# A change to a kernel

A Trainium2 kernel in raw Bass. Each change is traced through the code before it is run; then its result is given, and at the end why.

## The inputs

From the reference program:

~~~python
D_MODEL = 1024
BATCH = 1
SEQ = 512
DEPTH = 2
N_MIXERS = 2
N_LAYERS_A = (DEPTH + 1) // 2
N_LAYERS_B = DEPTH // 2
EPS = 1e-6
N_MOD = 6
MLA_HEADS = 16
Q_LORA = 512
KV_LORA = 256
QK_NOPE = 64
QK_ROPE = 32
V_HEAD = 64
ROPE_THETA = 10000.0
Q_BLOCK = 128
MASK_VALUE = -1e30
GDN_HEADS = 8
GDN_DK = 128
GDN_DV = 128
CONV_K = 4
CHUNK = 64
D_FF = 2816
N_EXPERTS = 8
TOP_K = 2
D_FF_EXPERT = 1408
MLA_IN = Q_LORA + KV_LORA + QK_ROPE
GDN_QKV = 2 * GDN_HEADS * GDN_DK + GDN_HEADS * GDN_DV
GDN_IN = GDN_QKV + GDN_HEADS * GDN_DV + 2 * GDN_HEADS
DEPTH_2 = 1
HEAD_DIM = 64
N_BRANCHES = 4
BRANCH_WIDTH = 256
RWKV_HEADS = 4
RWKV_WIDTH = RWKV_HEADS * HEAD_DIM
RWKV_DECAY_RANK = 64
RWKV_ICL_RANK = 64
RWKV_GATE_RANK = 128
RWKV_DECAY_SCALE = 0.606531
RWKV_LN_EPS = 64e-5
RWKV_COLS = 3 * RWKV_WIDTH + RWKV_DECAY_RANK + RWKV_ICL_RANK + RWKV_GATE_RANK
DIL_PATTERNS = ((128, 1), (512, 4), (2048, 16))
DIL_GROUPS = 3
DIL_HEADS_PER_GROUP = 4
DIL_QKV = DIL_HEADS * HEAD_DIM
def setup_inputs(seed=0):
    out = dict(first_inputs(seed))
    for name, value in second_inputs(seed + 1).items():
        if name != "x":
            out[name + "_2"] = value
    return out
def setup_inputs(seed=0):
    import zlib
    import numpy as np
    out = dict(_drawn_inputs(seed))
    spreads = {}
    factors = {'mla_q_norm': 6.69}
    for name, (base, spread) in spreads.items():
        noise = np.random.default_rng([zlib.crc32(name.encode()), seed]).standard_normal(out[name].shape)
        drawn = base * np.exp(spread * noise) if base else spread * noise
        out[name] = __import__('jax').numpy.asarray(drawn.astype(out[name].dtype))
    for name, factor in factors.items():
        out[name] = (out[name] * factor).astype(out[name].dtype)
    return out
~~~

## The kernel

This version passes the check below. Parts that the changes do not touch are left out, as marked.

~~~python
import math
from contextlib import ExitStack
import numpy as np
import concourse.bass as bass
from concourse import mybir
F32 = mybir.dt.float32
F32R = mybir.dt.float32r
I32 = mybir.dt.int32
ALU = mybir.AluOpType
ACT = mybir.ActivationFunctionType
AX = mybir.AxisListType.X
S = 512
P = 128
NEG = -1e30
FE = 1408
# ... lines 16 to 20 left out
def pieces(K, M, wide=2):
    out, off = [], 0
    KB, MB = K // P, M // P
    for m0 in range(0, MB, wide):
        mw = min(wide, MB - m0)
        most = 16 // max(mw, 2)
        step = -(-KB // -(-KB // most))
# ... lines 28 to 35 left out
    for _, k0, kc, m0, mw in pieces(K, M, wide):
# ... lines 37 to 49 left out
def tables():
# ... lines 51 to 53 left out
    sl = slopes(12).reshape(3, 4)
    for g, (win, d) in enumerate(DIL):
# ... lines 56 to 122 left out
def weights(a):
# ... lines 124 to 139 left out
    for e in range(2):
        sl = slice(e * FE, (e + 1) * FE)
# ... lines 142 to 159 left out
    for e in range(2):
        sl = slice(e * FE, (e + 1) * FE)
# ... lines 162 to 181 left out
NST = 3
FIRST = 8
# ... lines 184 to 187 left out
MUL, ADD, SUB, MAX, MIN = ALU.mult, ALU.add, ALU.subtract, ALU.max, ALU.min
# ... lines 189 to 195 left out
        for _ in range(n):
# ... lines 197 to 249 left out
class Sem:
    def __init__(self, nc, name, known, core):
        self.h, self.name, self.core = nc.alloc_semaphore("s_" + name), name, core
        self.n, self.at, self.known, self.joined = 0, {}, known.get(name), 0
    def up(self, *events, by=1):
        self.n += by
        for e in events:
            self.at[(self.core.side, e) if self.core.side else e] = self.n
        return self.h, by
    def find(self, event):
        keys = [(self.core.side, event), event] if self.core.side else [event]
# ... lines 261 to 264 left out
        if not self.core.side and (1, event) in self.at:
# ... lines 266 to 274 left out
    def now(self):
        return self, self.n
class Seq:
    def __init__(self, eng):
        self.do, self.seen = eng, {}
    def wait_ge(self, *marks):
        for sem, value in marks:
            if value > self.seen.get(sem.name, 0):
                self.do.wait_ge(sem.h, value)
                self.seen[sem.name] = value
def tt(e, out, x, y, op):
    return e.do.tensor_tensor(out, x, y, op)
# ... lines 287 to 290 left out
def act(e, out, x, f, **kw):
    return e.do.activation(out, x, f, **kw)
def free(use):
    return "free", use
class Space:
    pass
class Norm:
    def __init__(self, key, src, n, rs, gain, shift, dst, ring, src_ok, rs_ok, gain_ok=(), dst_ok=(), ring_ok=()):
        self.key, self.src, self.n, self.rs, self.gain, self.shift, self.dst, self.ring = key, src, n, rs, gain, shift, dst, ring
        self.src_ok, self.rs_ok, self.gain_ok, self.dst_ok, self.ring_ok = src_ok, rs_ok, gain_ok, dst_ok, ring_ok
class Core:
    def __init__(self, nc, d, items=None, stop=99):
# ... lines 303 to 306 left out
        self.side = 0
        self.P, self.A, self.V, self.G = (self.sem(n) for n in ("matmuls", "scalar", "vector", "pool"))
        self.L = [self.sem(f"load{i}") for i in range(NST)]
        self.E = [self.sem(f"first{i}") for i in range(FIRST - NST)]
        self.M = [self.sem(f"more{at}") for _, _, tiles in MORE.values() for at in tiles]
# ... lines 312 to 321 left out
        self.use = {}
# ... lines 323 to 325 left out
    def sem(self, name):
        s = Sem(self.nc, name, self.known, self)
        self.sems.append(s)
        return s
    def at(self, name, shape, tile, dt=F32):
        return self.nc.alloc_sbuf_tensor_at(name, shape, dt, offset=BASE_SBUF + -(-int(tile * TILE) // 32) * 32)
    def memory(self):
        nc = self.nc
        self.ps = [nc.psum_tensor(f"ps{i}", [P, 512], F32).__enter__() for i in range(8)]
# ... lines 335 to 340 left out
        self.mod = [small[:, o + 48 * i:o + 48 * i + 48] for i in range(2)]
# ... lines 342 to 345 left out
        self.prm, o = {}, 0
# ... lines 347 to 354 left out
        early = self.at("first", [P, FIRST - NST, 2048], 46)
# ... lines 356 to 360 left out
        self.sq = self.at("sq", [P, 512], 44)[:, :]
# ... lines 362 to 365 left out
    def take(self, use, at=None):
        if at is None:
            at = self.rot[self.turn % len(self.rot)]
            self.turn += 1
        before, self.prev[at], self.use[self.side, use] = self.prev[at], use, at
        marks = [s(free(before)) for s in (self.A, self.V) if s.has(free(before))] if before else []
        assert marks or not before or self.A.known is None, (use, before)
        return self.ps[at], marks
    def bank(self, use):
        at = self.side, use
        return self.ps[self.use.get(at, self.known.get("use", {}).get(at, 0))]
    def banks(self, order):
        self.rot, self.turn = list(order), 0
    def size(self, i):
        name, n, _ = self.list[i]
        _, k0, kc, m0, mw = self.parts[name][n]
        return k0, kc, m0, mw
    def sync_load(self, upto):
        s = self.s
        while self.sent < min(upto, len(self.list)):
# ... lines 386 to 395 left out
            elif i >= FIRST and self.opens[self.slot[i]] == "gu0_0":
                s.wait_ge(self.P(("wo", 0)))
# ... lines 398 to 406 left out
        for i, (name, n, _) in enumerate(self.list):
# ... lines 408 to 431 left out
    def raw(self, name, n):
        i = self.place[name, n]
        _, kc, _, mw = self.size(i)
        return i, self.stage(i)[:, 0:kc * mw * P].rearrange("p (k m) -> p k m", k=kc)
    def after(self, i):
        return next((j for j in range(i + 1, min(i + NST, len(self.list))) if not self.list[j][2]), None)
    def cut(self, i, half):
        _, kc, _, mw = self.size(i)
# ... lines 440 to 458 left out
    def act_ahead(self, name, n, more=True, halves=4):
        for j, half in list(self.due("a", name, n, more))[:halves]:
            self.made["a"].add((j, half))
            self.act_split(j, half)
    def dve_ahead(self, name, n, more=True, halves=4):
        for j, half in list(self.due("v", name, n, more))[:halves]:
            self.made["v"].add((j, half))
            self.dve_split(j, half)
    def halved(self, i):
        _, kc, _, mw = self.size(i)
# ... lines 469 to 471 left out
    def pe_gemm(self, key, name, ids, X, ok, at=(None, None), lead=1):
        p = self.p
        Xh, Xl = X
        KB = WSHAPE[name][0] // P
# ... lines 476 to 518 left out
    def mm(self, out, lhsT, rhs, start=True, stop=True):
        return self.p.do.matmul(out, lhsT, rhs, start=start, stop=stop, skip_group_check=True)
    def tr(self, out, in_, ident=None):
        return self.p.do.transpose(out, in_, self.c("ident") if ident is None else ident)
    def ada_sum(self, i, n):
        return self.begun[n] if (i, n) in self.early else self.part[n % 2]
    def dve_ada(self, i, n):
        v, V = self.v, self.V
# ... lines 527 to 532 left out
        for kk in range(1, 8):
# ... lines 534 to 536 left out
            stt(v, r, w[:, kk, :], self.cond[:, kk:kk + 1], r, MUL, ADD).then_inc(*V.up(*([("raw", k), ("part", i, n)] if kk == 7 else [])))
        yield
    def mod_bank(self, i, c):
        use = ("mod", i, c)
        if (0, use) not in self.use:
# ... lines 542 to 547 left out
        ps = self.mod_bank(i, c)
# ... lines 549 to 556 left out
        ps = self.mod_bank(i, c)
# ... lines 558 to 563 left out
    def dve_mod(self, i, c, n=None):
        v, cols = self.v, slice(8 * c, 8 * c + 8)
        for o in range(4):
            v.wait_ge(self.P(("ada", i, 4 * c + o)))
        use = ("mod", i, c)
        tt(v, self.mod[i][:, cols], self.bank(use)[:, 0:8], self.prm[f"ab{i}"][:, cols], ADD).then_inc(*self.V.up(use, free(use)))
    def dve_gain(self, key, i, which, norm):
        v = self.v
        o = (i * 2 + (which > 0)) * 8
        dst = self.col[:, o:o + 8]
        v.wait_ge(self.V(("mod", i, which)), self.V(("mod", i, which + 1)))
        stt(v, dst, self.mod[i][:, 8 * which + 8:8 * which + 16], 1.0, self.prm[norm], ADD, MUL).then_inc(*self.V.up((key, "gain")))
# ... lines 576 to 583 left out
    def act_rstd(self, use, D, eps, dst, event, *marks, bias=None):
        a, A = self.a, self.A
        a.wait_ge(self.P(use), *marks)
        act(a, dst, self.bank(use)[:, :], ACT.Ln, bias=self.c(eps), scale=1.0 / D).then_inc(*A.up(free(use)))
        a.wait_ge(A.now())
        kw = {} if bias is None else {"bias": bias}
        act(a, dst, dst, ACT.Exp, scale=-0.5, **kw).then_inc(*A.up(event))
    def pe_total(self, use, src, mark, ones=None, more=None):
        ps, vacant = self.take(use)
        ones = self.c("ones") if ones is None else ones
        self.p.wait_ge(mark, *vacant)
        z = self.mm(ps[:, :], ones, src, True, more is None)
        if more:
            self.p.wait_ge(more[1])
            z = self.mm(ps[:, :], ones, more[0], False, True)
# ... lines 599 to 601 left out
    def dve_norm(self, N, after=None):
        v, V = self.v, self.V
        def low(m):
            r, _ = self.ring_of(N, m)
            h, l = (t[:, m, :] for t in N.dst)
# ... lines 607 to 614 left out
        for m in range(N.n):
# ... lines 616 to 618 left out
            if m:
                low(m - 1)
        low(N.n - 1)
    def act_norm(self, N, after=None):
        a, A = self.a, self.A
        for m in range(N.n):
            r, _ = self.ring_of(N, m)
            h = N.dst[0][:, m, :]
# ... lines 627 to 629 left out
            else:
                act(a, h, r, ACT.Identity, bias=N.shift[:, m:m + 1]).then_inc(*A.up((N.key, "h", m)))
# ... lines 632 to 642 left out
    def act_high(self, key, dst, n, src, *marks):
        self.a.wait_ge(*marks)
        act(self.a, dst[0][:, n, :], src, ACT.Copy).then_inc(*self.A.up((key, "h", n)))
    def dve_low(self, key, dst, n, src, *marks, done=()):
        self.v.wait_ge(self.A((key, "h", n)), *marks)
        tt(self.v, dst[1][:, n, :], src, dst[0][:, n, :].bitcast(F32), SUB).then_inc(*self.V.up((key, "l", n), *done))
    def dve_add(self, key, m, src, g, mark, done=(), i=0, which=0):
        v, V = self.v, self.V
        v.wait_ge(mark, V(("mod", i, which)), V.now())
        stt(v, self.x[:, m, :], src, g[:, m:m + 1], self.x[:, m, :], MUL, ADD).then_inc(*V.up((key, "x", m), *done))
    def dve_sum(self, key, m, ring):
        v, V = self.v, self.V
# ... lines 655 to 657 left out
        tt(v, self.sq, self.sq, ring[m % len(ring)], ADD).then_inc(*V.up((key, "t", m)))
    def act_square(self, key, m, ring, scale, *marks):
        a = self.a
        dst = ring[m % len(ring)] if m else self.sq
        a.wait_ge(self.V((key, "x", m)), *marks)
        if m > len(ring):
            a.wait_ge(self.V((key, "t", m - len(ring))))
        act(a, dst, self.x[:, m, :], ACT.Square, scale=scale).then_inc(*self.A.up((key, "q", m)))
class Mla:
    def mla(self):
# ... lines 668 to 675 stand in the diff
        L.q, L.k = [q[:, i, :] for i in range(4)], [k[:, i, :] for i in range(4)]
        L.kr, L.tab = self.at("krope", [96, 512], 88)[:, :], self.at("tab", [P, 512], 89)[:, :]
        t, b, pt = self.at("tmp", [P, 4, 512], 90), self.at("prob", [P, 5, 512], 94), self.at("probt", [P, 4, 512], 99)
        L.tmp, L.sl, L.pt = [t[:, i, :] for i in range(4)], [b[:, i, :] for i in range(5)], [pt[:, i, :] for i in range(4)]
        L.rs, L.rq = L.sl[0], L.pt[0]
        L.XE = tuple(self.at(n, [P, 2, 512], o, F32R) for n, o in (("xkhi", 95), ("xklo", 97)))
        L.cols = [self.spare[:, 8 * i:8 * i + 8] for i in range(6)]
        L.scale = 96.0 ** -0.5
        sums = [t[:, s] for t in (L.tmp[0], L.tmp[1]) for s in (slice(0, 256), slice(256, 512))] + self.part
        self.early = {(0, n) for n in (0, 1, 3, 4, 6, 7)}
        self.begun = dict(zip((0, 1, 3, 4, 6, 7), sums))
        L.raw_ok = lambda m: self.V(("win", "raw", m))
# ... lines 688 to 701 stand in the diff
        return [(h, i) for h in range(16) for i in range(4)]
    def mla_project(self, L, g):
        yield from self.pe_gemm(("q", g), "wq", [g], L.X, self.normed("nq"), (5, 6))
        yield from self.pe_gemm(("k", g), f"wk{g}", [0], L.XK, self.normed("nk2"), (5, 6))
    def mla_pe(self, L):
        p, P_, A, V = self.p, self.P, self.A, self.V
# ... lines 708 to 711 left out
        ps, vacant = self.take("sqx")
        for m in range(8):
            p.wait_ge(A(("sqx", m)), *vacant)
            self.mm(ps[:, :], self.c("ones"), L.tmp[2 + m % 2], m == 0, m == 7).then_inc(*P_.up(("sqx", m), *(["sqx"] if m == 7 else [])))
        for n in (3, 4, 5, 6, 7):
            (self.pe_ada_raw if n == 5 else self.pe_ada)(0, n)
        for step, _ in enumerate(self.pe_gemm("win", "win", (2, 0, 1, 3), L.X, self.normed("n1"))):
            if step == 23:
                self.pe_total("sumk", L.tmp[1], V(("win", "sum", 5)))
        self.pe_total("sumq", L.tmp[0], V(("win", "sum", 3)))
        p.wait_ge(self.Dc("cst"))
# ... lines 723 to 729 stand in the diff
            h, i = units[n]
            w, k = (i + 1) * P, h % 4
            ps, vacant = self.take(("s", n))
            p.wait_ge(*vacant, A(("qe", h)), V(("qe", h)), A(("ke", h)), V("turned"))
            self.mm(ps[:, 0:w], L.q[k][:, i * P:(i + 1) * P], L.k[k][:, 0:w]).then_inc(*P_.up(("s", n)))
        def turn(n):
            w = (units[n][1] + 1) * P
            ps, vacant = self.take(("t", n))
            p.wait_ge(*vacant, A(("e", n)))
            for c in range(0, w, P):
                z = self.tr(ps[:, c:c + P], L.sl[n % 5][:, c:c + P])
# ... lines 741 to 774 stand in the diff
        a, A, P_, V = self.a, self.A, self.P, self.V
        (c0, c1), (h0, h1), (k0, k1) = self.heads
        n, w = self.prm_all.shape[1], self.cst_all.shape[1]
# ... lines 778 to 785 left out
        for m in range(8):
            if m >= 2:
                a.wait_ge(P_(("sqx", m - 2)))
            act(a, L.tmp[2 + m % 2], self.x[:, m, :], ACT.Square).then_inc(*A.up(("sqx", m)))
        a.do.dma_start(self.sq.bitcast(I32), self.d["pos"]).then_inc(*self.Do.up("pos", by=16))
# ... lines 791 to 793 left out
        self.act_ahead("win", 2, True, 2)
        self.act_norm(L.n1, lambda m: self.act_ahead("win", 2) if m == 0 else None)
        a.do.dma_start(L.tab, self.d["tab"][0]).then_inc(*self.Dt[0].up("tab", by=16))
        for pos, n in enumerate((2, 0, 1, 3)):
            self.act_ahead("win", n)
            if pos == 1:
                self.act_rstd("sumk", 256, "e6", L.rs, "rsk", V(("n1", "l", 7)))
                self.act_norm(L.nk)
                self.act_ahead("win", 1)
# ... lines 803 to 809 stand in the diff
                self.pinned = None
                self.pin("natural_log_exp_and_others")
        self.act_rstd("sumq", 512, "e6", L.rq, "rsq")
        a.wait_ge(self.Dc("cst"), self.Dp("prm"))
        def heads(n):
            self.act_ahead("wv", n)
# ... lines 816 to 826 stand in the diff
            if g >= 2:
                a.wait_ge(P_(("s", 8 * (g - 2) + 7)))
            for h in range(2):
                k = (2 * g + h) % 4
                act(a, L.q[k][0:64, :], self.bank(use)[64 * h:64 * h + 64, :], ACT.Copy).then_inc(*A.up(("qe", 2 * g + h), *([free(use)] if h else [])))
        def keys(g):
            use = (("k", g), 0)
            a.wait_ge(P_(use))
# ... lines 835 to 857 stand in the diff
                a.wait_ge(P_(("t", u)))
# ... lines 859 to 884 stand in the diff
        v.wait_ge(self.Do("pos"))
        v.do.tensor_copy(ang, self.sq.bitcast(I32)).then_inc(*V.up("posread"))
        v.wait_ge(V.now())
# ... lines 888 to 904 left out
        ts(v, L.cs[:, 1, :], ang, lim, -lim, MIN, MAX).then_inc(*V.up())
# ... lines 906 to 911 left out
        ts(v, L.cs[:, 0, :], ang, -lim, None, MAX).then_inc(*V.up("angles"))
    def mla_dve(self, L):
        v, V, P_, A = self.v, self.V, self.P, self.A
        cos, sin = L.cs[:, 0, :], L.cs[:, 1, :]
# ... lines 916 to 919 left out
        self.dve_ahead("win", 2, True, 1)
# ... lines 921 to 924 left out
        self.dve_ahead("win", 2, True, 1)
        self.dve_norm(L.n1, lambda m: self.dve_ahead("win", 2) if m == 0 else None)
        v.wait_ge(self.Dp("prm"), self.Dc("cst"))
        for pos, n in enumerate((2, 0, 1, 3)):
            self.dve_ahead("win", n)
            if pos == 1:
                self.dve_norm(L.nk)
                self.rope_angles(L, lambda: self.dve_ahead("win", 1))
            if pos == 2:
                v.wait_ge(A("sin"))
                ts(v, sin, sin, self.c("sgn"), None, MUL).then_inc(*V.up("rope"))
            for m in range(2 * n, min(2 * n + 2, 7)):
# ... lines 937 to 943 stand in the diff
                        tt(v, s, s, r, ADD).then_inc(*V.up(("win", "sum", m)))
                else:
                    b, r, r2 = self.bank(use), L.tmp[2], L.tmp[3]
                    v.wait_ge(V.now())
                    tt(v, r[0:32, :], b[0:32, :], cos[0:32, :], MUL).then_inc(*V.up())
                    tt(v, r2[0:32, :], b[32:64, :], sin[32:64, :], MUL).then_inc(*V.up(free(use)))
                    v.wait_ge(V.now())
                    tt(v, L.kr[64:96, :], r[0:32, :], r2[0:32, :], ADD).then_inc(*V.up("krope"))
# ... lines 952 to 958 stand in the diff
        def queries(g):
            use, r, r2 = (("q", g), 2 * g + 1), L.tmp[0], L.tmp[1]
# ... lines 961 to 967 left out
            for h in range(2):
                s = slice(32 * h, 32 * h + 32)
                tt(v, L.q[(2 * g + h) % 4][64:96, :], r[s, :], r2[s, :], ADD).then_inc(*V.up(("qe", 2 * g + h)))
        units = self.mla_units()
# ... lines 972 to 983 stand in the diff
            if n < 64:
                w = (units[n][1] + 1) * P
                c, sl = L.cols[n % 6], L.sl[n % 5]
# ... lines 987 to 1017 stand in the diff
                self.dve_add("wo", m, self.bank(("wo", m))[:, :], self.mod[0][:, 16:24], P_(("wo", m)), [free(("wo", m))], 0, 2)
                if m:
                    self.dve_sum("wo", m - 1, L.tmp[0:2])
class Ffn:
    def ffn_space(self):
        L = Space()
        L.X = tuple(self.at(n, [P, 8, 512], o, F32R) for n, o in (("fxhi", 46), ("fxlo", 54)))
        L.H = tuple(self.at(n, [P, 11, 512], o, F32R) for n, o in (("fhhi", 62), ("fhlo", 73)))
        L.acc = self.at("facc", [P, 8, 512], 84)
        t = self.at("ftmp", [P, 6, 512], 92)
        L.tmp = [t[:, i, :] for i in range(6)]
        L.rs = self.at("frs", [P, 512], 98)[:, :]
        return L
    def ffn_pe(self, L, layer, between=None, start=None):
        V = self.V
# ... lines 1033 to 1045 left out
    def ffn_act(self, L, layer, end, between=None, scaled=False):
        a, A, P_, V = self.a, self.A, self.P, self.V
        for e in range(2):
            k = f"gu{layer}_{e}"
            for j in range(11):
# ... lines 1051 to 1066 left out
                self.act_high((layer, e), L.H, j, r2, V((layer, "u", e, j)))
# ... lines 1068 to 1077 left out
    def ffn_dve(self, L, layer, end, between=None, scaled=None):
        v, V, P_, A = self.v, self.V, self.P, self.A
# ... lines 1080 to 1120 left out
        L = self.ffn_space()
        tmp, mark = L.tmp, list(self.fence)
        L.n = Norm("n2", lambda m: self.x[:, m, :], 8, L.rs, self.gain(0, 3), self.mod[0][:, 24:32], L.X, tmp,
                   lambda m: [self.V(("wo", "x", m))], [self.A("rs2")], [self.V(("n2", "gain"))], mark, mark)
# ... lines 1125 to 1178 left out
        L = Space()
        L.X = tuple(self.at(n, [P, 8, 512], o, F32R) for n, o in (("lxhi", 62), ("lxlo", 70)))
        L.H = tuple(self.at(n, [P, 11, 512], o, F32R) for n, o in (("lhhi", 46), ("lhlo", 78)))
        L.acc = self.at("lacc", [P, 8, 512], 89)
        t = self.at("ltmp", [P, 6, 512], 97)
        L.tmp = [t[:, i, :] for i in range(6)]
        L.rs = self.at("lrs", [P, 512], 57)[:, :]
        L.n = Space()
        L.n.key = "n6"
        return L
    def act_scaled(self, L, m):
        self.a.wait_ge(self.V(("w2", "x", m)), self.P(("wo2", 7)))
        act(self.a, L.X[0][:, m, :], self.x[:, m, :], ACT.Copy, scale=self.prm["fpre"][:, m:m + 1]).then_inc(*self.A.up(("n6", "h", m)))
# ... lines 1192 to 1195 left out
        L = self.last
# ... lines 1197 to 1202 left out
        ps, vacant = self.take("xtotal2")
# ... lines 1204 to 1207 left out
        self.ffn_pe(L, 2, start=start)
        self.pe_total("f2sum", self.sq, self.V(("f2", "t", 6)), more=(L.tmp[1], self.A(("f2", "q", 7))))
    def ffn2_act(self, L):
        a, A, V = self.a, self.A, self.V
        self.act_rstd("xtotal2", 1024, "e6", L.rs, "rs6")
        self.pin("silu_and_others")
        def end(m):
            dst = L.tmp[m % 2] if m else self.sq
# ... lines 1216 to 1218 left out
            act(a, dst, L.acc[:, m, :], ACT.Square).then_inc(*A.up(("f2", "q", m)))
        self.ffn_act(L, 2, end, scaled=True)
        self.act_rstd("f2sum", 1024, "e6", self.bank("f2sum")[:, :], "rs7")
    def ffn2_dve(self, L):
        v, V, A = self.v, self.V, self.A
# ... lines 1224 to 1226 left out
        self.ffn_dve(L, 2, end, scaled=(L.rs, A("rs6")))
        v.wait_ge(A("rs7"))
        for m in range(8):
            y, own = L.acc[:, m, :], m in (2, 5, 7)
            dst = self.bank(("dn2_1", m))[:, :] if own else y
            stt(v, dst, y, self.prm["fpost"][:, m:m + 1], self.bank("f2sum")[:, :], MUL, MUL).then_inc(*V.up(("f2", "n", m)))
            if own:
                v.wait_ge(V.now())
                tt(v, self.x[:, m, :], self.x[:, m, :], dst, ADD).then_inc(*V.up(("f2", "x", m)))
# ... lines 1236 to 1240 left out
class Gdn:
    LEVELS = (2, 4, 8, 16, 32, 64)
    def gdn(self):
        L = Space()
        L.X = tuple(self.at(n, [P, 8, 512], o, F32R) for n, o in (("gxhi", 46), ("gxlo", 54)))
        L.qkv, L.sz = self.at("qkv", [P, 24, 512], 62), self.at("gz", [P, 8, 512], 86)
        t = self.at("gtmp", [P, 6, 512], 94)
        L.tmp = [t[:, i, :] for i in range(6)]
        pad = self.at("gpad", [P, 3, 516], 100)
        L.pad = [pad[:, i, :] for i in range(3)]
        sm = self.at("gsmall", [P, 448], 100 + 3 * 516 / 512)
        L.small = sm[:, 0:384].rearrange("p (a n) -> p a n", a=12)
        L.ba = sm[:, 384:448].rearrange("p (c n) -> p c n", c=4)
        L.sm = lambda i: L.small[:, i, :]
        L.s3 = lambda i: L.small[:, i, :].rearrange("p (c h) -> p c h", c=4)
        L.of = lambda i, h: L.s3(i)[:, :, h:h + 1].broadcast_to([P, 4, P])
        L.rs = L.tmp[0]
        mark = list(self.fence)
        L.n = Norm("n3", lambda m: self.x[:, m, :], 8, L.rs, self.gain(1, 0), self.mod[1][:, 0:8], L.X, L.tmp[1:6],
                   lambda m: [self.V(("f0", "x", m))], [self.A("rs3")], [self.V(("n3", "gain"))], mark, mark)
# ... lines 1261 to 1266 left out
        wide, low = self.at("gwide", [P, 16, 512], 46), self.at("glow", [P, 16, 512], 20)
        more = self.at("gmore", [P, 9, 512], 94)
        slots = [t[:, i, :] for t in (wide, low, more) for i in range(t.shape[1])]
        slots = slots[0:40]
        L.lane = [slots[4 * i:4 * i + 4] for i in range(4)]
        L.ak, L.at = slots[20:24] + slots[16:20], slots[28:32] + slots[24:28]
        L.state = slots[32:36]
        L.X = tuple(self.at(n, [P, 8, 512], o, F32R) for n, o in (("gyhi", 62), ("gylo", 70)))
# ... lines 1275 to 1277 left out
        L.rounds = self.gdn_rounds()
# ... lines 1279 to 1288 left out
    def gdn_in_pe(self, L):
        p, P_, A = self.p, self.P, self.A
        self.pe_total("xs3", self.sq, self.V(("f0", "t", 6)), more=self.last_square)
        for k, _ in enumerate(self.pe_gemm("gin", "gin", range(16), L.X, self.normed("n3"), lead=2)):
            if k in (95, 143, 191, 239):
                self.pe_ada(1, 6 + k // 48 + (k > 94))
        for _ in self.pe_gemm("gba", "gba", [0], L.X, self.normed("n3")):
            pass
        ps, vacant = self.take("bat")
# ... lines 1298 to 1304 left out
        self.mm(ps[:, 32:64], self.c("ones"), L.sm(1)).then_inc(*P_.up("gsum"))
    def gdn_in_act(self, L):
# ... lines 1307 to 1336 left out
        act(a, L.sm(2), L.sm(2), ACT.Exp).then_inc(*A.up())
        a.wait_ge(A.now())
        act(a, L.sm(2), L.sm(2), ACT.Ln, bias=1.0).then_inc(*A.up("softplus"))
        act(a, L.sm(10)[:, 0:8], self.prm["alog"], ACT.Exp).then_inc(*A.up("alog"))
        act(a, L.s3(0), L.ba[:, :, 0:8], ACT.Exp, scale=-1.0).then_inc(*A.up("beta"))
        a.wait_ge(V("ksc"))
        act(a, L.sm(4), L.sm(4), ACT.Exp).then_inc(*A.up("ksc"))
        act(a, L.small[:, 5:7, :], L.small[:, 2:4, :], ACT.Exp).then_inc(*A.up("dec"))
    def gdn_in_dve(self, L):
# ... lines 1346 to 1384 left out
        v.do.reciprocal(L.sm(0), L.sm(0)).then_inc(*V.up("beta"))
# ... lines 1386 to 1406 left out
    def gdn_ada(self, L):
        done, n = {}, 0
# ... lines 1409 to 1414 left out
    def gdn_pe(self, L):
        p, P_, A, V, G = self.p, self.P, self.A, self.V, self.G
        done = self.gdn_ada(L)
        tri, ident, ones = self.c("tri"), self.c("ident"), self.c("ones")
        p.wait_ge(*self.fence)
        for r, live in enumerate(L.rounds):
# ... lines 1421 to 1423 left out
            for h, st in live:
# ... lines 1425 to 1440 left out
                elif st == 2:
# ... lines 1442 to 1445 left out
                    p.wait_ge(G(("qn", h)))
# ... lines 1447 to 1528 left out
    def gdn_act(self, L):
# ... lines 1530 to 1534 left out
        for r, live in enumerate(L.rounds):
# ... lines 1536 to 1538 left out
            for h, st in live:
                A0, A1, A2, A3 = L.lane[h % 4]
                qF, kF, vF = L.qkv[:, h, :], L.qkv[:, 8 + h, :], L.qkv[:, 16 + h, :]
                if st == 24:
                    rs = ss[:, h * 4:h * 4 + 4]
                    a.wait_ge(A(("ss", h, 3)))
                    act(a, rs, rs, ACT.Ln, bias=self.c("e6"), scale=1.0 / 128).then_inc(*A.up())
                    a.wait_ge(A.now())
                    act(a, rs, rs, ACT.Exp, scale=-0.5).then_inc(*A.up(("go", "rs", h)))
                elif st == 25:
                    a.wait_ge(A(("go", "rs", h)))
                    for c in range(4):
                        U = vF[:, c * P:(c + 1) * P]
                        act(a, U, U, ACT.Copy, scale=ss[:, h * 4 + c:h * 4 + c + 1]).then_inc(*A.up(*([("go", "o", h)] if c == 3 else [])))
# ... lines 1553 to 1557 left out
                if st == 0:
# ... lines 1559 to 1561 left out
                    act(a, A1, qF, ACT.Square).then_inc(*A.up(("gq", h)))
                    act(a, A2, kF, ACT.Square).then_inc(*A.up(("gk", h)))
                elif st == 1:
# ... lines 1565 to 1567 left out
                    act(a, A2, A2, ACT.Exp).then_inc(*A.up(("dt", h)))
                    a.wait_ge(P_(("bg", h)))
                    act(a, A0, self.bank(("bg", h))[:, :], ACT.Exp).then_inc(*A.up(("eg", h), free(("bg", h))))
# ... lines 1571 to 1584 left out
                elif 17 <= st < 24:
# ... lines 1586 to 1592 left out
                    act(a, state[:, 384:512], U, ACT.Square, accum_out=ss[:, h * 4 + c:h * 4 + c + 1]).then_inc(*A.up(("ss", h, c)))
    def gdn_dve(self, L):
        v, V, P_, A, G = self.v, self.V, self.P, self.A, self.G
        c3 = lambda ap: ap.rearrange("p (c i) -> p c i", c=4)
        done = self.gdn_ada(L)
# ... lines 1598 to 1600 left out
        more = modulation()
# ... lines 1602 to 1663 left out
    def gdn_pool(self, L):
# ... lines 1665 to 1669 left out
        for live in L.rounds:
            for h, st in live:
# ... lines 1672 to 1674 left out
                if st == 1:
                    g.wait_ge(A(("rq", h)))
                    tt(g, qF, qF, A3, MUL).then_inc(*G.up(("qn", h)))
# ... lines 1678 to 1749 left out
class Moe:
# ... lines 1751 to 1970 left out
    def route_sync(self, L):
        s = self.s
        for half in range(2):
            cols = slice(512 * half, 512 * half + 512)
# ... lines 1975 to 2110 left out
    def experts_act(self, L, tiles):
# ... lines 2112 to 2134 left out
        for r in range(8):
# ... lines 2136 to 2157 left out
            for m in range(2):
# ... lines 2159 to 2166 left out
                for t in range(n):
                    use, k = ("dn", r, m, t), L.y[r, m, t]
                    dst, y = L.out[k % 4], self.Dy[k % 4]
# ... lines 2170 to 2317 left out
class Branches:
# ... lines 2319 to 2409 left out
    def units_pe(self, U, between=None):
# ... lines 2411 to 2417 left out
        def turn(n):
            W = U.width(n)
# ... lines 2420 to 2456 left out
    def units_act(self, U, emit=None, between=None):
        a, A, V = self.a, self.A, self.V
        for n in range(U.N + U.ahead + 1):
            if n < U.N:
                c, sl, W = U.cols[n % 4], U.sl[n % len(U.sl)], U.width(n)
# ... lines 2462 to 2469 left out
    def units_dve(self, U, emit, fill=None):
        v, V, P_, A = self.v, self.V, self.P, self.A
        for n in range(U.N + U.ahead + 1):
            if n < U.N:
                segs, _ = U.units[n]
                c, sl, o = U.cols[n % 4], U.sl[n % len(U.sl)], 0
# ... lines 2476 to 2710 left out
    def diff_dve(self, L, D):
# ... lines 2712 to 2740 left out
        more = taps()
        def emit(n):
            h, i, mp = D.U.of[n]
            use, rl, dst = ("dif", "o", n), D.U.cols[n % 4][:, 6:7], D.O[:, i, h * 64:h * 64 + 64]
# ... lines 2745 to 2820 left out
    def merge_pe(self, L, M):
        p, P_ = self.p, self.P
        p.wait_ge(*self.fence)
        for m in range(8):
            for h in range(2):
                k = self.place["wb", 2 * m + h]
                hi, lo, wt = self.halved(k)
                for j in range(2):
                    n, cs = 2 * h + j, slice(j * P, (j + 1) * P)
# ... lines 2830 to 2915 left out
class Rwkv:
# ... lines 2917 to 2955 left out
    def rwkv_in_pe(self, L, R):
# ... lines 2957 to 2965 left out
        for m in range(2):
            cs = slice(m * P, (m + 1) * P)
# ... lines 2968 to 3006 left out
    def rwkv_in_act(self, L, R):
# ... lines 3008 to 3027 left out
        for m in range(2):
# ... lines 3029 to 3043 left out
            for n in range(4):
                use = ("tm", m, n)
                a.wait_ge(P_(use))
                act(a, R.tm[:, n, :, m * P:(m + 1) * P], self.bank(use)[:, :].rearrange("p (i f) -> p i f", i=4), ACT.Copy,
                    scale=-1.0 if n == 1 else 1.0).then_inc(*A.up(free(use)))
# ... lines 3049 to 3304 left out
    def rwkv_scan_dve(self, L, R):
# ... lines 3306 to 3312 left out
        for c in range(8):
# ... lines 3314 to 3338 left out
            if c % 2:
                O, mean, var = four(R.U[:, i, :]), R.mu[:, i, 0, :], R.mu[:, i, 1, :]
# ... lines 3341 to 3357 left out
    def rwkv_scan_pool(self, R):
# ... lines 3359 to 3362 left out
        for i in range(4):
            O, b = R.U[:, i, :], four(R.sn[:, i, :])
# ... lines 3365 to 3421 left out
~~~

## The check

Each version is built for the chip and then run in the instruction-level simulator with its race detector on. The run must end, and the outputs must be finite and agree with the reference within bounds. A version can fail by a data race, a semaphore race, a deadlock, NaN or inf, wrong values, a read of memory that it has not written, or a refusal by the build. The simulator fills memory that was never written with NaN and refuses most reads of bytes that still belong to an earlier tile.

## Change 1, to the kernel above

~~~diff
--- before.py
+++ after.py
@@ -668,8 +668,12 @@
         L = Space()
         L.X = tuple(self.at(n, [P, 8, 512], o, F32R) for n, o in (("xhi", 46), ("xlo", 54)))
         L.XK = tuple(t[:, 4:6, :] for t in L.X)
-        L.V, L.O = self.at("mlav", [P, 4, 1024], 62), self.at("mlao", [P, 4, 1024], 70)
-        L.raw = L.O[:, :, :].rearrange("p a b -> p (a b)").rearrange("p (m n) -> p m n", n=512)
+        L.V = self.at("mlav", [P, 4, 8, 192], 62)
+        ot = self.at("mlao", [P, 4, 512], 74)
+        early = [self.at(n, [P, 2, 512], o) for n, o in (("mlaoa", 52), ("mlaob", 60))]
+        L.OT = [early[i % 2][:, i // 2, :] for i in range(4)] + [ot[:, i, :] for i in range(4)]
+        low = self.at("mlaraw", [P, 4, 512], 84)
+        L.raw = [low[:, i, :] for i in range(4)] + [ot[:, i, :] for i in range(4)]
         L.cs = self.at("rope", [P, 2, 512], 78)
         L.q = [self.at("mlaq", [96, 4, 512], 80)[:, i, :] for i in range(1)]
         q, k = self.at("mlaqh", [96, 4, 512], 80), self.at("mlakh", [96, 4, 512], 84)
@@ -688,14 +692,15 @@
         L.n1 = Norm("n1", lambda m: self.x[:, m, :], 8, L.rs, self.gain(0, 0), self.mod[0][:, 0:8], L.X, L.tmp,
                     lambda m: [self.Dx("x")], [self.A("rs1")], [self.V(("n1", "gain"))],
                     (), [self.P(("sqx", 7))])
-        L.nq = Norm("nq", lambda m: L.raw[:, m, :], 4, L.rq, self.prm["qn"], None, L.X, L.tmp,
+        L.nq = Norm("nq", lambda m: L.raw[m], 4, L.rq, self.prm["qn"], None, L.X, L.tmp,
                     lambda m: [L.raw_ok(m)], [self.A("rsq")], (), [self.P(("win", 6))], [self.V("krope"), self.P("sumq")])
-        L.nk = Norm("nk", lambda m: L.raw[:, 4 + m, :], 2, L.rs, self.prm["kvn"], None, L.XE, [L.raw[:, 6, :], L.raw[:, 7, :]],
+        L.nk = Norm("nk", lambda m: L.raw[4 + m], 2, L.rs, self.prm["kvn"], None, L.XE, [L.raw[6], L.raw[7]],
                     lambda m: [L.raw_ok(4 + m)], [self.A("rsk")])
         self.banks(range(7))
         self.mla_pe(L)
         self.mla_act(L)
         self.mla_dve(L)
+        self.mla_pool(L)
         self.fence = [s.now() for s in (self.P, self.A, self.V, self.G)]
         self.x_ok = [self.V(("wo", "x", 7))]
     def mla_units(self):
@@ -723,7 +728,7 @@
         self.pe_gemm_tok("wv", "wv", range(4), L.XE, self.normed("nk"))
         for _ in self.mla_project(L, 0):
             pass
-        self.banks(range(5))
+        self.banks(range(3))
         units = self.mla_units()
         more = None
         def scores(n):
@@ -741,34 +746,30 @@
             z.then_inc(*P_.up(("t", n)))
         def values(n):
             h, i = units[n]
-            ps, vacant = self.take(("o", n))
-            p.wait_ge(*vacant, A(free(("t", n))), A(("v", h // 4, 3)))
+            if i == 0:
+                _, vacant = self.take(("oh", h), at=3 + h % 2)
+                p.wait_ge(*vacant)
+            ps, side = self.bank(("oh", h)), slice(64 * (h % 2), 64 * (h % 2) + 128)
+            p.wait_ge(A(free(("t", n))), A(("v", h // 4, 3)), self.G("ones"))
             for j in range(i + 1):
-                z = self.mm(ps[:, 0:64], L.pt[n % 4][:, j * P:(j + 1) * P], L.V[:, j, h * 64:h * 64 + 64], j == 0, j == i)
+                z = self.mm(ps[:, i * P:(i + 1) * P], L.V[:, j, h // 2, side], L.pt[n % 4][:, j * P:(j + 1) * P], j == 0, j == i)
             z.then_inc(*P_.up(("o", n)))
         for n in range(64 + 4):
-            if n % 8 == 0 and n < 56:
-                more = self.mla_project(L, n // 8 + 1)
-            step = more if n % 8 and n < 64 else iter(())
+            if n % 8 == 0:
+                more = self.mla_project(L, n // 8 + 1) if n < 56 else iter(())
             if n < 64:
                 scores(n)
-            next(step, None)
+            if n % 8 in (1, 2, 3, 4):
+                next(more, None)
             if 3 <= n < 67:
                 turn(n - 3)
-            next(step, None)
+            if n % 8 in (1, 2, 3, 4, 5, 6):
+                next(more, None)
             if n > 3:
                 values(n - 4)
-            next(step, None)
             if n >= 8 and (n - 8) % 4 == 0 and (n - 8) // 4 < 12:
                 self.pe_ada(0, 8 + (n - 8) // 4)
         self.banks(range(7))
-        for m in range(8):
-            ps, vacant = self.take(("ot", m))
-            p.wait_ge(*vacant)
-            for i in range(4):
-                p.wait_ge(A(free(("o", 4 * (2 * m + 1) + i))))
-                z = self.tr(ps[:, i * P:(i + 1) * P], L.O[:, i, m * P:(m + 1) * P])
-            z.then_inc(*P_.up(("ot", m)))
         for _ in self.pe_gemm("wo", "wo", range(4), L.X, lambda q: [V(("ot", "l", q))]):
             pass
     def mla_act(self, L):
@@ -803,7 +804,7 @@
             for m in range(2 * n, min(2 * n + 2, 6)):
                 r = (L.tmp[0], L.pt[1], L.pt[2], L.pt[3], L.tmp[1], L.tmp[2])[m]
                 a.wait_ge(V(("win", "raw", m)), V(("n1", "l", 7)))
-                act(a, r, L.raw[:, m, :], ACT.Square).then_inc(*A.up(("win", "sq", m)))
+                act(a, r, L.raw[m], ACT.Square).then_inc(*A.up(("win", "sq", m)))
             if pos == 1:
                 a.wait_ge(V("angles"))
                 act(a, L.cs[:, :, :], L.cs[:, :, :], ACT.Sin).then_inc(*A.up("sin"))
@@ -816,11 +817,12 @@
             for t in range(4):
                 use = ("wv", n, t)
                 a.wait_ge(P_(use))
-                act(a, L.V[:, t, 256 * n:256 * n + 256], self.bank(use)[:, 0:256], ACT.Copy).then_inc(*A.up(free(use), ("v", n, t)))
+                dst = L.V[:, t, 2 * n:2 * n + 2, :].rearrange("p g (s c) -> p g s c", c=64)[:, :, 0:3:2, :]
+                act(a, dst, self.bank(use)[:, 0:256].rearrange("p (g s c) -> p g s c", g=2, s=2), ACT.Copy).then_inc(*A.up(free(use), ("v", n, t)))
         self.act_ahead("wv", 0)
         self.act_norm(L.nq, heads)
         for m in range(2):
-            self.act_high("nk2", L.XK, m, L.raw[:, 6 + m, :], P_(("win", 6)))
+            self.act_high("nk2", L.XK, m, L.raw[6 + m], P_(("win", 6)))
         def queries(g):
             use = (("q", g), 2 * g)
             a.wait_ge(P_(use))
@@ -835,23 +837,21 @@
             for h in range(2):
                 k = (2 * g + h) % 4
                 act(a, L.k[k][0:64, :], self.bank(use)[64 * h:64 * h + 64, :], ACT.Copy).then_inc(*A.up(("ke", 2 * g + h), *([free(use)] if h else [])))
+        def share(h, cs):
+            top, low = slice(64 * (h % 2), 64 * (h % 2) + 64), slice(64 - 64 * (h % 2), 128 - 64 * (h % 2))
+            r = L.tmp[2][top, cs]
+            a.wait_ge(P_(("o", 4 * h + (cs.stop - 1) // P)), *([V(("od", h - 2))] if h > 1 else [V(("nq", "l", 3))]))
+            act(a, r, self.bank(("oh", h))[low, cs], ACT.Ln).then_inc(*A.up())
+            a.wait_ge(A.now())
+            act(a, r, r, ACT.Exp, scale=-1.0).then_inc(*A.up(("share", h, cs.stop)))
         units = self.mla_units()
         self.act_ahead("wq", 0)
         queries(0)
         self.act_ahead("wk0", 0)
         keys(0)
+        self.act_ahead("wq", 1, False)
         for n in range(64 + 4):
             g = n // 8 + 1
-            if n < 64:
-                w = (units[n][1] + 1) * P
-                c, sl = L.cols[n % 6], L.sl[n % 5]
-                a.wait_ge(V(("nm", n)))
-                act(a, sl[:, 0:w], sl[:, 0:w], ACT.Exp, bias=c[:, 5:6], scale=L.scale, accum_out=c[:, 4:5]).then_inc(*A.up(("e", n)))
-            if n % 8 == 2 and g < 8:
-                self.act_ahead("wq", g, False)
-                self.act_ahead(f"wk{g}", 0, False)
-            if n % 8 == 4 and g < 8:
-                keys(g)
             if 3 <= n < 67:
                 u = n - 3
                 w = (units[u][1] + 1) * P
@@ -859,26 +859,43 @@
                 if u >= 4:
                     a.wait_ge(P_(("o", u - 4)))
                 act(a, L.pt[u % 4][:, 0:w], self.bank(("t", u))[:, 0:w], ACT.Copy).then_inc(*A.up(free(("t", u))))
-            if n % 8 == 3 and g < 8:
+            if n < 64:
+                w = (units[n][1] + 1) * P
+                sl = L.sl[n % 5]
+                a.wait_ge(V(("nm", n)))
+                act(a, sl[:, 0:w], sl[:, 0:w], ACT.Exp, bias=L.cols[n % 6][:, 5:6], scale=L.scale).then_inc(*A.up(("e", n)))
+            if n % 8 == 4 and g < 8:
+                self.act_ahead(f"wk{g}", 0, False)
                 queries(g)
+            if n % 8 == 6 and g < 8:
+                keys(g)
             if n > 3:
-                u = n - 4
-                h, i = units[u]
-                a.wait_ge(P_(("o", u)), V(("rl", u)))
-                if u < 4:
-                    a.wait_ge(V(("nk", "l", 1)))
-                act(a, L.O[:, i, h * 64:h * 64 + 64], self.bank(("o", u))[:, 0:64], ACT.Copy, scale=L.cols[u % 6][:, 6:7]).then_inc(*A.up(free(("o", u))))
+                h, i = units[n - 4]
+                if h == 15:
+                    share(h, slice(i * P, (i + 1) * P))
+                elif i == 3:
+                    share(h, slice(0, 512))
             if n % 8 == 7 and g < 7:
                 self.act_ahead("wq", g + 1, False)
-        for m in range(8):
-            if m == 0:
-                a.wait_ge(P_(("o", 63)))
-            self.act_high("ot", L.X, m, self.bank(("ot", m))[:, :], P_(("ot", m)))
+            if 56 <= n < 63:
+                self.across_act(L, n - 56)
+            if n in (61, 63):
+                self.act_ahead("wo", 0, n == 63)
+        self.across_act(L, 7)
         for n in range(4):
             self.act_ahead("wo", n)
             for m in (2 * n, 2 * n + 1):
                 self.act_square("wo", m, L.tmp[0:2], 1.0, *([V("posread")] if m == 0 else []))
         self.last_square = L.tmp[1], A(("wo", "q", 7))
+    def across_act(self, L, m):
+        marks = [self.V(("od", 2 * m)), self.V(("od", 2 * m + 1)), self.P((("k", 7), 0))]
+        if m > 5:
+            marks.append(self.V(("ot", "l", m - 6)))
+        self.act_high("ot", L.X, m, L.OT[m], *marks)
+    def mla_pool(self, L):
+        g = self.g
+        g.wait_ge(self.V(("mod", 0, 1)))
+        g.do.memset(L.V[:, :, :, 64:128], 1.0).then_inc(*self.G.up("ones"))
     def rope_angles(self, L, between):
         v, V, A = self.v, self.V, self.A
         ang, turns = L.pt[2], L.pt[3]
@@ -937,7 +954,7 @@
                 use = ("win", m)
                 v.wait_ge(P_(use))
                 if m < 6:
-                    v.do.tensor_copy(L.raw[:, m, :], self.bank(use)[:, :]).then_inc(*V.up(free(use), ("win", "raw", m)))
+                    v.do.tensor_copy(L.raw[m], self.bank(use)[:, :]).then_inc(*V.up(free(use), ("win", "raw", m)))
                     if m not in (0, 4):
                         r, s = (None, L.pt[1], L.pt[2], L.pt[3], None, L.tmp[2])[m], L.tmp[0 if m < 4 else 1]
                         v.wait_ge(A(("win", "sq", 0 if m < 4 else 4)), A(("win", "sq", m)), V.now())
@@ -952,7 +969,7 @@
         self.dve_ahead("wv", 0)
         self.dve_norm(L.nq, lambda m: self.dve_ahead("wv", m))
         for m in range(2):
-            self.dve_low("nk2", L.XK, m, L.raw[:, 6 + m, :])
+            self.dve_low("nk2", L.XK, m, L.raw[6 + m])
         v.wait_ge(V("krope"))
         for k in range(4):
             v.do.tensor_copy(L.k[k][64:96, :], L.kr[64:96, :]).then_inc(*V.up("turned"))
@@ -972,12 +989,18 @@
         self.dve_ahead("wq", 0)
         queries(0)
         self.dve_ahead("wk0", 0)
+        self.dve_ahead("wq", 1, False)
         v.wait_ge(self.Dt[0]("tab"))
         def modulation():
             for n in range(8, 20):
                 yield from self.dve_ada(0, n)
                 if n % 4 == 0 and n > 8:
                     self.dve_mod(0, n // 4 - 1)
+        def weigh(h, cs, *events):
+            top = slice(64 * (h % 2), 64 * (h % 2) + 64)
+            b = self.bank(("oh", h))
+            v.wait_ge(A(("share", h, cs.stop)))
+            tt(v, L.OT[h // 2][top, cs], b[top, cs], L.tmp[2][top, cs], MUL).then_inc(*V.up(*events))
         more = modulation()
         for n in range(64 + 4):
             g = n // 8 + 1
@@ -987,31 +1010,32 @@
                 v.wait_ge(P_(("s", n)))
                 if n >= 5:
                     v.wait_ge(P_(("t", n - 5)))
-                if n >= 6:
-                    v.wait_ge(A(free(("o", n - 6))))
                 v.do.tensor_tensor_reduce(sl[:, 0:w], self.bank(("s", n))[:, 0:w], L.tab[:, 512 - w:512], 1.0, NEG, ADD, MAX, c[:, 0:1]).then_inc(
                     *V.up(free(("s", n))))
                 v.wait_ge(V.now())
                 ts(v, c[:, 5:6], c[:, 0:1], -L.scale, None, MUL).then_inc(*V.up(("nm", n)))
-            if n % 8 == 2 and g < 8:
-                self.dve_ahead("wq", g, False)
+            if n % 8 == 4 and g < 8:
                 self.dve_ahead(f"wk{g}", 0, False)
-            if n % 8 == 3 and g < 8:
                 queries(g)
             if n > 3:
-                c = L.cols[(n - 4) % 6]
-                v.wait_ge(A(("e", n - 4)))
-                v.do.reciprocal(c[:, 6:7], c[:, 4:5]).then_inc(*V.up(("rl", n - 4)))
+                h, i = units[n - 4]
+                if h == 15:
+                    weigh(h, slice(i * P, (i + 1) * P), *([("od", h), free(("oh", h))] if i == 3 else []))
+                elif i == 3:
+                    weigh(h, slice(0, 512), ("od", h), free(("oh", h)))
             if n % 8 == 7 and g < 7:
                 self.dve_ahead("wq", g + 1, False)
             if n > 1:
                 next(more, None)
+            if 56 <= n < 63:
+                self.dve_low("ot", L.X, n - 56, L.OT[n - 56])
+            if n in (61, 63):
+                self.dve_ahead("wo", 0, n == 63)
         for _ in more:
             pass
         self.dve_mod(0, 4)
         self.dve_gain("n2", 0, 3, "nf0")
-        for m in range(8):
-            self.dve_low("ot", L.X, m, self.bank(("ot", m))[:, :], P_(("ot", m)), done=[free(("ot", m))])
+        self.dve_low("ot", L.X, 7, L.OT[7])
         for n in range(4):
             self.dve_ahead("wo", n)
             for m in (2 * n, 2 * n + 1):
~~~

### Trace

**Step 1. Hunks in order.**
- `Mla` space: `L.V` becomes [P,4,8,192] at 62. `L.OT` is `mlaoa` at 52, `mlaob` at 60 and `mlao` at 74. `L.raw` becomes a list over `mlaraw` at 84 and `mlao` at 74.
- Norms: `nq` and `nk` use the list. `self.mla_pool(L)` is added.
- PE: rotation shrinks from 5 banks to 3. `("oh", h)` goes in bank 3 + h%2. `values` writes transposed output with V as stationary. The projection is stepped at other trips, and the closing transposes go.
- ACT: V copy is strided, `share` is new, exp loses `accum_out`, and transposed-probability copies move before exp. `across_act` and early `wo` halves are added.
- Pool: memset of ones, event `ones`.
- DVE: `weigh` replaces the reciprocal, the wait on `free(("o", n - 6))` goes, and `dve_low("ot", ...)` moves into the loop.

**Step 2. Space.** `L.V` has 4·8·192 = 6144 floats, 12 tiles, so 62 to 74. `mlao` takes 74 to 78, rope 78 to 80, q 80 to 84 and k 84 to 88. `mlaraw` shares 84 to 88 with k. The early output tiles lie on X tiles 6 and 7. Nothing goes above the existing `probt` range, so the questions concern aliases.

**Step 3. raw against k.** Does "turned" overwrite raw 0..3 while it is needed? DVE writes `L.k[k][64:96, :]` after `dve_norm(L.nq)`, whose lows wait for ACT's highs, and those wait for the DVE instructions that read raw. ACT's square readers were awaited through `A(("win", "sq", m))`. ACT writes rows 0:64 only after `P((("k", g), 0))`; that projection follows the q projection, which waits on `self.normed("nq")`. The raw readers precede it. `raw[6]` and `raw[7]` become OT[6] and OT[7], first written at head 12, long after `nk2`.

**Step 4. Ones.** The first-load buffer is 5·2048 floats at 46, ending at 66, so it overlaps `L.V`. The memset waits on `V(("mod", 0, 1))`. That DVE instruction waits on `P(("ada", 0, 4..7))`, with `mod 0` covering the earlier four by the printed waits; the consuming lines are partly omitted. ACT fills segments 0 and 2 of each 192 through `0:3:2`, while Pool fills segment 1. PE waits on `self.G("ones")` before reading. Pool touches SBUF only, which is legal.

**Step 5. Matmul arithmetic.** For even h the stationary slice is 0:128: V in rows 0..63 and ones in 64..127. For odd h it is 64:192, with sums in rows 0..63 and V in 64..127. `low` and `top` match both cases. `pt` holds keys by queries, so the output is features by queries, and head h lands in half h%2 of OT[h//2]. That is the layout the old transposes produced. Each query block i starts its own group at j==0. As the Trainium skill's "PSUM — Partial Sum Buffer" states, that clears bits and not data. Blocks finish one after another, so sums in the earlier columns survive.

**Step 6. Projection trips.** The `gin` marker 239 fits one yield per output block and K block, 32·8 = 256. A `wq` piece then has 2·4 yields and `wk` has 2, ten in all. The new loop gives 4·2 + 2 = 10 calls in trips 1..6. Q ends in trip 4 and k in trip 6, exactly where ACT reads `queries` and `keys`. The yield's exact place is omitted; by count nothing is lost.

**Step 7. Rotation over three banks.** The order is s(n-1), t(n-4), s(n), t(n-3). s(n) reuses the bank of t(n-5), freed by ACT in trip n-2. t(n-3) reuses the bank of s(n-1), freed by DVE in trip n-1. No cycle appears. `oh(h+2)` is taken in trip 4h+12, while `weigh(h)` is in trip 4h+7.

**Step 8. Removed wait on cols.** DVE at n rewrites `cols[n % 6]`, last read by exp n-6. It waits on `P(("t", n - 5))`, which waited on `A(("e", n - 5))`, later on ACT than exp n-6. The dropped wait is replaced.

**Step 9. Output tiles against X.** `across_act` 6 writes tile 52, OT[0], and waits on `("ot", "l", 0)`. `across_act` 7 writes tile 53, which is OT[2] and not OT[1], while the mark names `("ot", "l", 1)`. Is low 2 covered? It is issued in DVE trip 58, and `V(("od", 15))`, which is also awaited, comes from trip 67 on the same counter. X[1][6] and X[1][7] lie on OT[1] and OT[3]; their readers are earlier DVE lows and ACT highs 1 and 3, before the awaited highs. For the shared scratch, `tmp[2]` has one half per parity, guarded by `V(("od", h - 2))`.

**Step 10. Who else touches an oh bank while it is read?** For h < 15, `share` and `weigh` start after block i == 3, and PE has moved to the other bank, so there is no overlap. Head 15 differs: `if h == 15: share(h, slice(i * P, (i + 1) * P))`. Its bank is 3 + 1 = 4.

ACT trip 64 issues the copy of t(61), which raises `free(("t", 61))`. It then waits on `P(("o", 60))` and runs Ln over bank 4, columns 0:128. PE trip 65 runs `turn(62)` and then `values(61)`: here i == 1, so no take, and the only waits are `A(free(("t", n)))`, the V copy and `ones`. The first was raised before the Ln. `values(61)` writes bank 4, columns 128:256, all partitions.

Could `turn(62)` hold PE back? It needs `A(("e", 62))`, from ACT trip 62, and the bank of s(63), freed by DVE in trip 63. Neither follows the Ln. So the Ln's read and the matmul's write in one bank have no order between them, and both become ready around the same moment. The same repeats for blocks 1 and 2 (values 62 and 63). DVE's `weigh` of block 0 also reads bank 4 with nothing holding back `values(62)`.

**Step 11. Do disjoint columns excuse it?** The skill's "PSUM — Partial Sum Buffer" says two engines on one bank and one 32-partition quadrant collide even at different columns, reads included, and asks for guards by bank. The Ln reads rows 0..63 for odd h and the matmul writes all four quadrants, so the quadrants meet.

**Step 12. Remaining place.** DVE's low for m = 0..6 in trips 56..62 waits on ACT in the same trip, which waits on k 7 from trip 54 and older `od` events; no loop forms. The early `wo` halves depend on omitted load lines, which are not judged.

**Step 13. Weighing.** The layout, counts and aliases hold. The one fault found is bank 4 in head 15: ACT and DVE read finished blocks while PE writes later ones, with no semaphore between. The forecast is a PSUM bank conflict reported as a race. The doubt left is whether the detector compares banks or only bytes.

Verdict before the run: it fails with a data race (chance of passing: 27 in 100).

### Result

The version failed with a data race.

~~~text
PsumBankConflict: PSUM bank conflict (core 0): PE WRITE(ps4) and the earlier Activation READ(ps4) both use PSUM bank 4, partitions 0-31, and nothing orders them: the earlier instruction is Activation instruction #310 and engine PE is only synchronized with Activation instructions through #309.
Prior Instruction I-2245 : ACT Activation wait:S[s_matmuls]>=264 out=[dt.float32@tmp_302_set+132096:[[2048, 64], [1, 128]]] in=[dt.float32@ps4_set:[[512, 64], [1, 128]], 0, 1, 0] func=ActivationFunctionType.Ln  update:S[s_scalar]++1
Current Instruction I-1474 :  PE Matmult wait:S[s_scalar]>=301 out=[dt.float32@ps4_set+128:[[512, 128], [1, 128]]] in=[dt.float32@probt_304_set+512:[[2048, 128], [1, 128]], dt.float32@mlav_291_set+1408:[[6144, 128], [1, 128]]] start_tensor_calc=True stop_tensor_calc=False tile_size=(128, 128) tile_position=(0, 0) 
~~~

## Trying a fix

Step 10 found this fault. Activation #310 is head 15's Ln on ps4; matmul I-1474 writes `ps4_set+128`, block 1, waiting only for `s_scalar` 301. Reading bank 4 only after block 3 supplies the order without extra PE waits; the `weigh` split carries the same slip.

~~~diff
--- before.py
+++ after.py
@@ -872,7 +872,5 @@
             if n > 3:
                 h, i = units[n - 4]
-                if h == 15:
-                    share(h, slice(i * P, (i + 1) * P))
-                elif i == 3:
+                if i == 3:
                     share(h, slice(0, 512))
             if n % 8 == 7 and g < 7:
@@ -1020,7 +1018,5 @@
             if n > 3:
                 h, i = units[n - 4]
-                if h == 15:
-                    weigh(h, slice(i * P, (i + 1) * P), *([("od", h), free(("oh", h))] if i == 3 else []))
-                elif i == 3:
+                if i == 3:
                     weigh(h, slice(0, 512), ("od", h), free(("oh", h)))
             if n % 8 == 7 and g < 7:
~~~

Head 15 now follows the path of heads 0 to 14: `share` waits for `("o", 63)`, the last write to bank 4, and `weigh` waits for `share`. The events `("od", 15)` and `free(("oh", 15))` remain, so `across_act` 7 and the next bank user keep their marks. No wait is added that could close a loop. The risk is a fault hidden behind this one, most likely in the early `wo` halves, whose load and split lines are partly omitted. Chance of passing: 83 in 100.

The patched version passed the check.

The pass confirms that reading head 15's bank after block 3 removes the reported conflict, and no fault showed in the early `wo` halves, where the forecast guessed at left-out lines; the patched version was not run on a chip. The patch cures the fault. It gives up head 15's block-by-block reads beside PE's later blocks. No run tested the `weigh` hunk alone. Another place to mend is `values`, where PE could wait for the reads of the earlier block; no run tried it.

## Why change 1 failed

The Trainium skill's "PSUM — Partial Sum Buffer" sets the conflict per bank and 32-partition quadrant, reads included. Before the change each unit had its own `self.take(("o", n))`: its reader waited for `P_(("o", u))`, after which no further matmul of that unit came, and the bank's next user waited for the read through `vacant`. By that page an overlap in time on the chip raises `PSUM_COLLISION`, and colliding reads mostly return wrong data; not run there.

The trace in hindsight. The forecast was right. Step 10 decided it: it named the very pair of instructions that the message reports and showed that neither of `turn(62)`'s waits follows the Ln. Step 11 supplied the bank and quadrant rule. The result settles step 13's doubt: the checker objected although the columns differ. Step 10's further conflict, DVE's `weigh` against `values(62)`, was not reported; the patched version does not have it. Step 6 inferred the yields from a count and step 12 left the early `wo` loads open; both lean on left-out lines, and the patched version passed with them unchanged.

To carry over. When a change starts reading a PSUM bank before its last block is written, check that each later matmul into that bank and a quadrant being read waits for the read, or that the read waits for the last matmul; separate columns in one bank and quadrant are no protection.
